# A change to a kernel

A Trainium2 kernel in Tile. Each change is traced through the code before it is run; then its result is given, and at the end why.

## The inputs

From the reference program:

~~~python
D_MODEL = 1024
BATCH = 1
SEQ = 256
DEPTH = 2
N_MEM = 256
N_Q_HEADS = 8
N_KV_HEADS = 2
HEAD_DIM = 64
Q_GROUP = N_Q_HEADS // N_KV_HEADS
WINDOW = 128
BLOCK = 128
ROT_DIM = HEAD_DIM // 4
ROPE_THETA = 500000.0
SSM_WIDTH = D_MODEL // 2
SSM_GROUP = 16
SSM_GROUPS = SSM_WIDTH // SSM_GROUP
SSM_STATE = 64
POOL_WINDOWS = (2, 4, 8, 16)
POOL_WIDTH = D_MODEL // 2
POOL_GROUP = POOL_WIDTH // len(POOL_WINDOWS)
X_HEADS = 4
X_HEAD_DIM = D_MODEL // X_HEADS
D_FF = 2816
N_EXPERTS = 8
TOP_K = 2
D_FF_EXPERT = 3584
N_BRANCHES = 3
Q_WIDTH = N_Q_HEADS * HEAD_DIM
KV_WIDTH = N_KV_HEADS * HEAD_DIM
ATTN_WIDTH = Q_WIDTH
SPLITS = (Q_WIDTH, Q_WIDTH + KV_WIDTH, Q_WIDTH + 2 * KV_WIDTH, Q_WIDTH + 2 * KV_WIDTH + SSM_WIDTH, Q_WIDTH + 2 * KV_WIDTH + SSM_WIDTH + POOL_WIDTH)
IN_WIDTH = SPLITS[-1] + N_BRANCHES * D_MODEL
DN_ALPHA = (2.0 * DEPTH) ** 0.25
DN_BETA = (8.0 * DEPTH) ** -0.25
N_DENSE = (DEPTH + 1) // 2
N_MOE = DEPTH // 2
LN_EPS = 1e-5
NEG_INF = -1e30
~~~

The reference program's inputs, by name, type and shape:

~~~text
x: float32 [1, 256, 1024]
mem: float32 [1, 256, 1024]
w_in: float32 [2, 1024, 4864]
b_gate: float32 [2, 3072]
attn_sinks: float32 [2, 8]
ssm_a_re: float32 [2, 32, 64]
ssm_a_im: float32 [2, 32, 64]
ssm_log_dt: float32 [2, 32]
ssm_b_re: float32 [2, 32, 64, 16]
ssm_b_im: float32 [2, 32, 64, 16]
ssm_c_re: float32 [2, 32, 16, 64]
ssm_c_im: float32 [2, 32, 16, 64]
ssm_d: float32 [2, 512]
ssm_w_glu: float32 [2, 512, 1024]
pool_w: float32 [2, 4, 128, 128]
pool_scale: float32 [2, 512]
w_br_attn: float32 [2, 512, 1024]
w_br_ssm: float32 [2, 512, 1024]
w_br_pool: float32 [2, 512, 1024]
w_o: float32 [2, 1024, 1024]
ln1_g: float32 [2, 1024]
ln1_b: float32 [2, 1024]
xa_wq: float32 [2, 1024, 1024]
xa_wkv: float32 [2, 1024, 2048]
xa_wo: float32 [2, 1024, 1024]
ln2_g: float32 [2, 1024]
ln2_b: float32 [2, 1024]
ffn_w_gu: float32 [1, 1024, 5632]
ffn_w_down: float32 [1, 2816, 1024]
moe_w_router: float32 [1, 1024, 8]
moe_b_router: float32 [1, 8]
moe_w_gu: float32 [1, 8, 1024, 7168]
moe_w_down: float32 [1, 8, 3584, 1024]
ln3_g: float32 [2, 1024]
ln3_b: float32 [2, 1024]
~~~

## The kernel

This version passes the check below. Parts that the changes do not touch are left out, as marked.

~~~python
import math
from contextlib import ExitStack
import numpy as np
import concourse.bass as bass
import concourse.tile as tile
from concourse import mybir
from concourse.bass import ds
from concourse._compat import with_exitstack
F32 = mybir.dt.float32
F32R = mybir.dt.float32r
I32 = mybir.dt.int32
AF = mybir.ActivationFunctionType
# ... lines 13 to 15 left out
P = 128
S = 256
D = 1024
KD = D // P
L = 2
CH = 2048
HC = 1024
# ... lines 23 to 25 left out
NT = 16
POOLW = (2, 4, 8, 16)
DFF = 2816
NFB = DFF // P
E = 8
# ... lines 31 to 52 left out
NCC = _o
# ... lines 54 to 75 left out
def _ws(w):
    k, n = w.shape
    a = w.reshape(k // P, P, n // P, P).transpose(1, 2, 0, 3).reshape(P, -1, CH)
    return a.transpose(1, 0, 2)
def _xs(w):
    k, n = w.shape
    a = w.reshape(k // P, P, n).transpose(1, 0, 2).reshape(P, -1, CH)
    return a.transpose(1, 0, 2)
def _pack_weights(d):
    out = []
    qperm = np.concatenate([np.concatenate([np.arange(HD) + HD * j, np.arange(HD) + HD * (4 + j)]) for j in range(4)])
    for l in range(L):
        w = d["w_in"][l]
        out.append(_ws(w[:, 768:1280]))
        out.append(_xs(w[:, 0:512][:, qperm]))
        out.append(_xs(w[:, 512:768]))
        out.append(_ws(w[:, 1280:1792]))
        wg = w[:, 1792:].reshape(D, 3, D)
        out.append(_ws(wg[:, 2]))
        out.append(_ws(d["w_br_pool"][l]))
        out.append(_ws(wg[:, 0]))
        out.append(_ws(wg[:, 1]))
        out.append(_ws(d["w_br_attn"][l][qperm]))
        wg = d["ssm_w_glu"][l].reshape(512, 2, 4, P).transpose(0, 2, 1, 3).reshape(512, 1024)
        out.append(_ws(wg))
# ... lines 101 to 108 stand in the diff
            out.append(_ws(wg))
            out.append(_xs(d["ffn_w_down"][0]))
    for e in range(E):
        wg = d["moe_w_gu"][0, e].reshape(KD, P, 2, NEB, 512).transpose(3, 2, 1, 0, 4)
        wg = wg.reshape(2 * NEB, P, KD, 512).reshape(2 * NEB, P, 2, CH).transpose(0, 2, 1, 3)
        out.append(wg.reshape(4 * NEB, P, CH))
        out.append(_xs(d["moe_w_down"][0, e]))
    return np.ascontiguousarray(np.concatenate(out, axis=0))
def _pack_params(d):
    r = np.zeros((L, P, NPC), np.float32)
    for l in range(L):
        def put(name, a):
            r[l, :, PC[name][0]:PC[name][1]] = a.reshape(P, -1)
        def st(a):
            return a.reshape(NT, P).T
        put("bg", d["b_gate"][l].reshape(24, P).T)
        put("psc", d["pool_scale"][l].reshape(4, P).T)
        put("dsk", d["ssm_d"][l].reshape(4, P).T)
        put("ar", st(d["ssm_a_re"][l]))
        put("ai", st(d["ssm_a_im"][l]))
        put("ldt", st(np.repeat(d["ssm_log_dt"][l][:, None], 64, axis=1)))
        put("snk", np.tile(d["attn_sinks"][l][None, :], (P, 1)))
        for nm, key, tr in (("bre", "ssm_b_re", False), ("bim", "ssm_b_im", False),
# ... lines 132 to 135 left out
            blk = np.zeros((NT, 2, 64, 2, 16), np.float32)
            a = a.reshape(NT, 2, 64, 16)
            blk[:, 0, :, 0] = a[:, 0]
            blk[:, 1, :, 1] = a[:, 1]
            put(nm, blk.reshape(NT, P, 32).transpose(1, 0, 2))
        put("pw", d["pool_w"][l].transpose(1, 0, 2))
    return r
# ... lines 143 to 162 stand in the diff
        if stop != "tap:" + name or lcur[0] != 0 or not cond:
            return
        n = int(np.prod(ap.shape[1:]))
        if ap.dtype != F32:
            ap = ap.bitcast(F32)
        dims = " ".join("abcd"[:len(ap.shape) - 1])
        if len(ap.shape) > 2:
            ap = ap.rearrange("p " + dims + " -> p (" + dims + ")")
# ... lines 171 to 177 stand in the diff
    cst = cp.tile([P, NCC], F32, name="cst")
    nc.sync.dma_start(cst, cst_in)
    def C(name):
        return cst[:, CC[name][0]:CC[name][1]]
    ident = C("id")
    def hi_of(dst, src, scale=1.0):
        A.activation(dst, src, AF.Copy, scale=scale)
    def lo_of(dst, src, hi):
        V.tensor_sub(dst, src, hi.bitcast(F32))
    pos = [0]
    def wnext(src=None):
        raw = fifo.tile([P, CH], F32, tag="raw", name="raw")
        if src is None:
            src = w_in[pos[0]]
            pos[0] += 1
        nc.sync.dma_start(raw, src)
        made = {}
        def get(c0, c1):
            h = c0 // HC
            if h not in made:
                hi = wsp.tile([P, HC], F32R, tag="whi", name="whi")
                lo = wsp.tile([P, HC], F32R, tag="wlo", name="wlo")
                r = raw[:, h * HC:(h + 1) * HC]
                hi_of(hi, r)
                lo_of(lo, r, hi)
                made[h] = (hi, lo)
            return [t[:, c0 - h * HC:c1 - h * HC] for t in made[h]]
        return get
    def mm3(ps, whi, wlo, xhi, xlo, first, last):
        T.matmul(ps, whi, xhi, start=first, stop=False)
        T.matmul(ps, whi, xlo, start=False, stop=False)
# ... lines 209 to 215 stand in the diff
        hi_of(hi, r3)
        lo_of(lo, r3, hi)
    def new_xt():
        return (xp.tile([P, KD, S], F32R, tag="xhi", name="xhi"),
                xp.tile([P, KD, S], F32R, tag="xlo", name="xlo"))
    def layer_norm(l, i, f, xt=True):
        with tc.tile_pool(name=f"ln{l}{i}", bufs=2, reuse_waits="tile") as lp:
            return layer_norm_in(l, i, f, xt, lp)
    def layer_norm_in(l, i, f, xt, lp):
        g = lp.tile([P, D], F32, name="lng", bufs=1)
        b = lp.tile([P, D], F32, name="lnb", bufs=1)
        nc.sync.dma_start(g, ln_in[l, 2 * i:2 * i + 1, :].to_broadcast([P, D]))
# ... lines 228 to 260 stand in the diff
    V.memset(halfpi, math.pi / 2)
    def ws_gemm(nob, kt, act, sink):
        per = 16 // kt
        w = None
        for ob in range(nob):
            if ob % per == 0:
                w = wnext()
            ps = psw.tile([P, 512], F32, tag="wk", name="ps")
# ... lines 269 to 272 left out
    def xs_step(accs, act, w, c0, k, nw, first, last):
        width = min(nw, 512)
        cols = [w(c0 + n * width, c0 + (n + 1) * width) for n in range(nw // width)]
        for m in range(2):
            ah = act[0][:, k, m * P:(m + 1) * P]
            al = act[1][:, k, m * P:(m + 1) * P]
            for n, (wh, wl) in enumerate(cols):
                T.matmul(accs[m][n], ah, wh, start=first, stop=False)
            for n, (wh, wl) in enumerate(cols):
                T.matmul(accs[m][n], ah, wl, start=False, stop=False)
            for n, (wh, wl) in enumerate(cols):
                T.matmul(accs[m][n], al, wh, start=False, stop=last)
    def xs_gemm(accs, act, kt, nw):
        w = None
        for k in range(kt):
            c0 = k * nw % CH
            if c0 == 0:
                w = wnext()
            xs_step(accs, act, w, c0, k, nw, k == 0, k == kt - 1)
# ... lines 292 to 303 stand in the diff
        V.scalar_tensor_tensor(r, n, -0.693359375, c, op0=ALU.mult, op1=ALU.add)
        V.scalar_tensor_tensor(r, n, 2.12194440e-4, r, op0=ALU.mult, op1=ALU.add)
        co = [1.0 / math.factorial(i) for i in range(9)]
        V.tensor_scalar(q, r, co[8], co[7], op0=ALU.mult, op1=ALU.add)
        for i in range(6, -1, -1):
            V.tensor_mul(q, q, r)
            V.tensor_scalar(q, q, co[i], None, op0=ALU.add)
# ... lines 311 to 317 stand in the diff
        return par
    def ssm_params(l, mp, par, b8, b4, b2):
        par2 = b8([P, NPC - NPK], F32, "par2")
        nc.sync.dma_start(par2, par_in[l, :, NPK:])
        def Q(name):
            if PC[name][0] < NPK:
# ... lines 324 to 338 stand in the diff
        V.scalar_tensor_tensor(rr, kk, -6.28125, th, op0=ALU.mult, op1=ALU.add)
        V.scalar_tensor_tensor(rr, kk, -0.0019350051879882812, rr, op0=ALU.mult, op1=ALU.add)
        V.scalar_tensor_tensor(rr, kk, -(TWO_PI - 6.28125 - 0.0019350051879882812), rr, op0=ALU.mult, op1=ALU.add)
        h, h2, sn, cs = t("s_h"), t("s_h2"), t("s_sn"), t("s_cs")
        V.tensor_scalar(h, rr, 0.5, None, op0=ALU.mult)
        V.tensor_mul(h2, h, h)
        sc = [(-1.0) ** i / math.factorial(2 * i + 1) for i in range(7)]
        cc = [(-1.0) ** i / math.factorial(2 * i) for i in range(8)]
        V.tensor_scalar(sn, h2, sc[6], sc[5], op0=ALU.mult, op1=ALU.add)
        for i in range(4, -1, -1):
            V.tensor_mul(sn, sn, h2)
            V.tensor_scalar(sn, sn, sc[i], None, op0=ALU.add)
        V.tensor_mul(sn, sn, h)
        V.tensor_scalar(cs, h2, cc[7], cc[6], op0=ALU.mult, op1=ALU.add)
# ... lines 353 to 355 left out
        are, aim, t1 = t("s_are"), t("s_aim"), t("s_t1")
        V.tensor_mul(aim, sn, cs)
        V.scalar_tensor_tensor(aim, aim, 2.0, r, op0=ALU.mult, op1=ALU.mult)
        V.tensor_mul(t1, sn, sn)
        V.tensor_scalar(t1, t1, -2.0, 1.0, op0=ALU.mult, op1=ALU.add)
        V.tensor_mul(are, t1, r)
        inv, num, fre, fim = t("s_inv"), t("s_num"), t("s_fre"), t("s_fim")
        V.tensor_mul(t1, Q("ar"), Q("ar"))
# ... lines 364 to 379 left out
        V.tensor_scalar(thi, tn, 65536.0, MAGIC, op0=ALU.mult, op1=ALU.add)
# ... lines 381 to 398 left out
        bt = []
        for i in range(4):
            ps = psa.tile([P, 512], F32, tag="acc", name="ps")
# ... lines 402 to 407 left out
        A.activation(nci.rearrange("p t c -> p (t c)"), Q("cim"), AF.Copy, scale=-1.0)
        cre = v3(Q("cre"))
        car = mp.tile([P, NT, 32], F32, name="car")
        nca = mp.tile([P, NT, 32], F32, name="nca")
        u = b2([P, NT, 32], "cm_u")
# ... lines 413 to 415 left out
        u = b2([P, NT, 32], "cm_u")
# ... lines 417 to 420 left out
        GP.memset(cb, 0.0)
        ps = psa.tile([P, 512], F32, tag="acc", name="ps")
        for i in range(NT):
            q, j = divmod(i, 4)
            o = ps[32 * j:32 * j + 32, 32 * q:32 * q + 32]
            T.matmul(o, bb[0][:, i, :], cre[:, i, :], start=True, stop=False, tile_position=(0, 32 * j))
            T.matmul(o, bb[1][:, i, :], nci[:, i, :], start=False, stop=True, tile_position=(0, 32 * j))
        for j in range(4):
            V.tensor_copy(cb[32 * j:32 * j + 32, :, 32 * j:32 * j + 32],
                          ps[32 * j:32 * j + 32, :P].rearrange("p (q c) -> p q c", q=4))
        bgh = mp.tile([P, 24], F32, name="bgh")
        V.tensor_scalar(bgh, Q("bg"), 0.5, None, op0=ALU.mult)
# ... lines 433 to 453 stand in the diff
            for m in range(2):
                A.copy(qkv[:, m, 0:512], accs[m][0])
                A.copy(qkv[:, m, 512:768], accs[m][1][:, :256])
                qk = qkv[:, m, 0:640].rearrange("p (h d) -> p h d", d=HD)
                t1, t2 = qk[:, :, 0:8], qk[:, :, 8:16]
                cs = C("cos")[:, m * 8:(m + 1) * 8].unsqueeze(1).to_broadcast([P, 10, 8])
                sn = C("sin")[:, m * 8:(m + 1) * 8].unsqueeze(1).to_broadcast([P, 10, 8])
                ra = wk2([P, 10, 8], "ra")
                rb = wk2([P, 10, 8], "rb")
                rc = wk2([P, 10, 8], "rc")
                V.tensor_mul(ra, t1, cs)
                V.tensor_mul(rb, t2, sn)
                V.tensor_sub(ra, ra, rb)
                V.tensor_mul(rb, t2, cs)
                V.tensor_mul(rc, t1, sn)
                V.tensor_add(t2, rb, rc)
                V.tensor_copy(t1, ra)
            up = b4([P, 4, S + 16], F32, "up")
            sa = b4([P, 4, S + 16], F32, "sa")
            sb = b4([P, 3, S + 16], F32, "sb")
            GP.memset(up[:, :, 0:16], 0.0)
            GP.memset(sa[:, :, 0:16], 0.0)
            GP.memset(sb[:, :, 0:16], 0.0)
            def up_sink(ob, ps):
                A.copy(up[:, ob, 16:], ps)
            ws_gemm(4, KD, xt, up_sink)
            V.tensor_add(sa[:, :, 16:], up[:, :, 16:], up[:, :, 15:S + 15])
            V.tensor_add(sb[:, :, 16:], sa[:, 1:4, 16:], sa[:, 1:4, 14:S + 14])
# ... lines 482 to 509 stand in the diff
            iota = C("iota")
            def ssm_half(hf):
                qs = (2 * hf, 2 * hf + 1)
                tabs = []
                for j in range(4):
                    ctab = wk.tile([P, 2, P], F32, tag="ctab", name="ctab", bufs=4)
                    stab = wk.tile([P, 2, P], F32, tag="stab", name="stab", bufs=4)
                    a = wk.tile([P, 2, P], F32, tag="ph_a", name="ph_a")
                    b = wk.tile([P, 2, P], F32, tag="ph_b", name="ph_b")
                    for tt, q in enumerate(qs):
                        GP.tensor_scalar(a[:, tt, :], iota, sp["thi"][:, 4 * q + j:4 * q + j + 1], None, op0=ALU.mult)
                    GP.tensor_scalar(b, a, MAGIC, MAGIC, op0=ALU.add, op1=ALU.subtract)
                    GP.tensor_sub(a, a, b)
                    for tt, q in enumerate(qs):
                        GP.tensor_scalar(b[:, tt, :], iota, sp["tlo"][:, 4 * q + j:4 * q + j + 1], None, op0=ALU.mult)
                    GP.tensor_add(a, a, b)
                    GP.tensor_scalar(b, a, MAGIC, MAGIC, op0=ALU.add, op1=ALU.subtract)
                    GP.tensor_sub(a, a, b)
                    A.activation(b, a, AF.Abs)
                    A.activation(stab, a, AF.Sin, scale=SIN_SCALE)
                    A.activation(ctab, b, AF.Sin, scale=-SIN_SCALE, bias=halfpi)
                    tabs.append((ctab, stab))
                    tap('ctab', ctab, hf == 0 and j == 0)
                    tap('stab', stab, hf == 0 and j == 0)
                sts = []
                for j in range(4):
                    ps = psa.tile([P, 512], F32, tag="acc", name="ps")
# ... lines 537 to 560 left out
                    sst = wk.tile([P, 2, 2, P + 1], F32, tag="sst", name="sst", bufs=4)
                    GP.memset(sst[:, :, :, 0:1], 0.0)
                    n1 = wk2([P, 2, 2, P], "sm1")
                    n2 = wk2([P, 2, 2, P], "sm2")
# ... lines 565 to 568 left out
                    sts.append(sst)
                for tt, q in enumerate(qs):
                    py = psa.tile([P, 512], F32, tag="acc", name="py")
                    T.matmul(py[:, :P], sp["cb"][:, q, :], us[:, q, 0, :], start=True, stop=False,
                             skip_group_check=True)
                    for c in range(2):
                        for par_ in range(2):
                            w = (sp["car"], sp["nca"], sp["cre"], sp["nci"])[2 * par_ + c]
# ... lines 577 to 580 left out
                    ysb = wk2([P, 2, P], "ysb")
                    V.scalar_tensor_tensor(ysb, us[:, q], Q("dsk")[:, q:q + 1],
                                           py[:, :S].rearrange("p (r j) -> p r j", r=2), op0=ALU.mult, op1=ALU.add)
                    A.activation(yg[:, q, :].rearrange("p (j r) -> p r j", r=2), ysb, AF.Gelu_apprx_tanh)
            for hf in range(2):
                ssm_half(hf)
# ... lines 587 to 593 stand in the diff
                    T.transpose(ps[:, j * P:(j + 1) * P], qkv[:, m, j * P:(j + 1) * P], ident)
                A.copy(qt[:, :, m * P:(m + 1) * P], ps.rearrange("p (j t) -> p j t", j=4))
            ps = psa.tile([P, 512], F32, tag="acc", name="ps")
# ... lines 597 to 604 stand in the diff
                nhb = 512 // kn
                pts = []
                for a in range(2):
                    s_sb = b4([P, 4, kn], F32, "att_s")
                    mx = sm.tile([P, 4], F32, tag="mx", name="mx")
                    for hb in range(4 // nhb):
                        ps = psa.tile([P, 512], F32, tag="acc", name="ps")
                        pv = ps.rearrange("p (h s) -> p h s", h=nhb)
                        for hh in range(nhb):
                            j = hb * nhb + hh
                            T.matmul(pv[:, hh, :], qt[64 * a:64 * a + 64, j, n * P:(n + 1) * P],
                                     kt_[64 * a:64 * a + 64, 0:kn], start=True, stop=True)
# ... lines 617 to 619 left out
                    snk = Q("snk")[:, 4 * a:4 * a + 4]
                    mm_ = sm.tile([P, 4], F32, tag="mm_", name="mm_")
                    nm = sm.tile([P, 4], F32, tag="nm", name="nm")
                    es_ = sm.tile([P, 4], F32, tag="es_", name="es_")
                    den = sm.tile([P, 4], F32, tag="den", name="den")
                    V.scalar_tensor_tensor(mm_, mx, 0.125, snk, op0=ALU.mult, op1=ALU.max)
                    V.tensor_scalar(nm, mm_, -1.0, None, op0=ALU.mult)
                    V.tensor_sub(es_, snk, mm_)
                    A.activation(es_, es_, AF.Exp)
# ... lines 629 to 633 left out
                    for h in range(4):
                        V.tensor_scalar(s_sb[:, h, :], s_sb[:, h, :], den[:, h:h + 1], None, op0=ALU.mult)
                    pt = b4([P, 4, n + 1, P], F32, "att_pt")
                    for hb in range(4 // nhb):
                        ps = psa.tile([P, 512], F32, tag="acc", name="ps")
                        for hh in range(nhb):
                            for b in range(n + 1):
                                c = (hh * (n + 1) + b) * P
                                T.transpose(ps[:, c:c + P], s_sb[:, hb * nhb + hh, b * P:(b + 1) * P], ident)
                        A.copy(pt[:, hb * nhb:(hb + 1) * nhb].rearrange("p h b t -> p (h b t)"), ps)
                    pts.append(pt)
                po = psa.tile([P, 512], F32, tag="acc", name="po")
                for a in range(2):
                    for j in range(4):
                        for b in range(n + 1):
                            T.matmul(po[64 * a:64 * a + 64, j * P:(j + 1) * P],
                                     qkv[:, b, 640 + 64 * a:640 + 64 * a + 64], pts[a][:, j, b, :],
                                     start=(b == 0), stop=(b == n))
                p3 = po.rearrange("p (j t) -> p j t", j=4)
                hi_of(o_hi[:, :, n * P:(n + 1) * P], p3)
                lo_of(o_lo[:, :, n * P:(n + 1) * P], p3, o_hi[:, :, n * P:(n + 1) * P])
# ... lines 655 to 660 stand in the diff
                    A.activation(gt[:, ob, :], ps, AF.Tanh, scale=0.5, bias=sp["bgh"][:, 8 * idx + ob:8 * idx + ob + 1])
                ws_gemm(8, KD, xt, sink)
                return gt
            def branch(gt, act, first):
                def sink(ob, ps):
# ... lines 666 to 672 stand in the diff
            gt = gates(2)
            mg = b8([P, 8, S], F32, "mg")
            branch(gt, (u_hi, u_lo), True)
# ... lines 676 to 697 stand in the diff
                                       op0=ALU.mult, op1=ALU.subtract)
            ws_gemm(8, 4, (y_hi, y_lo), glu_sink)
            branch(gt1, (h_hi, h_lo), False)
            tap('mg', mg)
            tap('hh', h_hi)
            g_hi = b8([P, 8, S], F32R, "g_hi")
            g_lo = b8([P, 8, S], F32R, "g_lo")
            for ob in range(8):
# ... lines 706 to 733 stand in the diff
                den = sm.tile([P, 4], F32, tag="xden", name="xden")
                for hb in range(2):
                    ps = psa.tile([P, 512], F32, tag="acc", name="ps")
                    pv = ps.rearrange("p (h s) -> p h s", h=2)
                    for hh in range(2):
                        h = 2 * hb + hh
                        for k in range(2):
                            T.matmul(pv[:, hh, :], qt[:, 2 * h + k, m * P:(m + 1) * P], kt_[:, 2 * h + k, :],
                                     start=(k == 0), stop=(k == 1))
                    V.tensor_reduce(mx[:, 2 * hb:2 * hb + 2], pv, axis=AX.X, op=ALU.max)
                    nm = sm.tile([P, 2], F32, tag="xnm", name="xnm")
                    V.tensor_scalar(nm, mx[:, 2 * hb:2 * hb + 2], -0.0625, None, op0=ALU.mult)
                    for hh in range(2):
                        h = 2 * hb + hh
                        A.activation(s_sb[:, h, :], pv[:, hh, :], AF.Exp, bias=nm[:, hh:hh + 1], scale=0.0625,
                                     accum_out=den[:, h:h + 1])
                V.reciprocal(den, den)
                for h in range(4):
                    V.tensor_scalar(s_sb[:, h, :], s_sb[:, h, :], den[:, h:h + 1], None, op0=ALU.mult)
                for b in range(2):
                    ps = psa.tile([P, 512], F32, tag="acc", name="ps")
# ... lines 755 to 762 stand in the diff
                for c in range(2):
                    for b in range(2):
                        T.matmul(pv[:, c, :], vv[:, b, (2 * h + c) * P:(2 * h + c + 1) * P], pt[:, b, h, :],
                                 start=(b == 0), stop=(b == 1))
                hs = o_hi[:, 2 * h:2 * h + 2, :]
                hi_of(hs, pv)
# ... lines 769 to 774 stand in the diff
            mp = es.enter_context(tc.tile_pool(name="ff", bufs=2, reuse_waits="tile"))
            base = pos[0]
# ... lines 777 to 783 stand in the diff
                act = hs.pop(i)
                for kk in range(2):
                    xs_step(accs, act, w, kk * D, kk, D, i == 0 and kk == 0, i == NFB // 2 - 1 and kk == 1)
            for hb in range(NFB):
                w = wnext(w_in[base + hb])
                ps = psw.tile([P, 512], F32, tag="wk", name="ps")
                for gu in range(2):
                    for k in range(KD):
                        c = (gu * KD + k) * P
                        mm3(ps[:, gu * S:(gu + 1) * S], *w(c, c + P), xt[0][:, k, :], xt[1][:, k, :],
                            k == 0, k == KD - 1)
                if hb % 2 == 0:
                    hh = mp.tile([P, 2, S], F32R, tag="hh", name="hh", bufs=3)
                    hl = mp.tile([P, 2, S], F32R, tag="hl", name="hl", bufs=3)
                    hs[hb // 2] = (hh, hl)
                hh, hl = hs[hb // 2]
                sl = mp.tile([P, S], F32, tag="sl", name="sl")
                A.activation(sl, ps[:, :S], AF.Silu)
                h = mp.tile([P, S], F32, tag="h", name="h")
                V.tensor_mul(h, sl, ps[:, S:])
                hi_of(hh[:, hb % 2, :], h)
                lo_of(hl[:, hb % 2, :], h, hh[:, hb % 2, :])
# ... lines 806 to 810 left out
    def moe(l, xt):
        with ExitStack() as es:
            mp = es.enter_context(tc.tile_pool(name="moe", bufs=1, reuse_waits="tile"))
            wk = es.enter_context(tc.tile_pool(name="moew", bufs=2, reuse_waits="tile"))
            psg = es.enter_context(tc.tile_pool(name="mpg", bufs=4, space=PSUM))
            psd = es.enter_context(tc.tile_pool(name="mpd", bufs=2, space=PSUM))
            pst = es.enter_context(tc.tile_pool(name="mpt", bufs=2, space=PSUM))
            wr = mp.tile([P, KD, E], F32, name="wr")
            nc.sync.dma_start(wr.rearrange("p k e -> p (k e)"), wr_in)
            br = mp.tile([P, E], F32, name="br")
# ... lines 821 to 834 left out
            sh = [P, 2, E]
            sh4 = [P, 2, E, E]
            def t(name, s=sh):
                return mp.tile(s, F32, name=name)
# ... lines 839 to 887 left out
            acc = mp.tile([P, 2, D], F32, name="macc")
            GP.memset(acc, 0.0)
            iota = C("iota")
            def prepare(slot_col):
# ... lines 892 to 900 left out
                for i, src in enumerate((xn_hi, xn_lo)):
                    for kq in range(2):
# ... lines 903 to 907 left out
                        dst = xg[i][:, 4 * kq:4 * kq + 4, :].rearrange("p k t -> p (k t)")
# ... lines 909 to 913 left out
            def gate_up(xg, src):
# ... lines 915 to 934 left out
                p3 = ps.rearrange("p (j t) -> p j t", j=4)
# ... lines 936 to 938 left out
            def down(pd, ht, nb, src):
                for c in range(2):
                    w = wnext(src(c))
                    for kk in range(2):
                        j = 2 * c + kk
                        st = nb == 0 and j == 0
# ... lines 945 to 950 left out
            def scatter(pd, pet, cw):
                y_hi = wk.tile([P, D], F32R, tag="myh", name="myh", bufs=1)
                y_lo = wk.tile([P, D], F32R, tag="myl", name="myl", bufs=1)
# ... lines 954 to 971 left out
            for e in range(E):
                xg, pet = nxt
                pd = None
                for nb in range(NEB):
# ... lines 976 to 981 left out
                    if nb == 0:
                        pd = [psd.tile([P, 512], F32, tag="dn", name="dn") for _ in range(2)]
# ... lines 984 to 992 left out
            with tc.If(n_max > P):
                with tc.For_i(0, E, 1) as i:
# ... lines 995 to 997 left out
                    s2 = wk.tile([P, 2, E], F32, tag="s2", name="s2", bufs=1)
                    c2 = wk.tile([P, 2, E], F32, tag="c2", name="c2", bufs=1)
                    se = wk.tile([P, 2], F32, tag="se", name="se", bufs=1)
                    ce = wk.tile([P, 2], F32, tag="ce", name="ce", bufs=1)
                    ohb = oh.unsqueeze(1).to_broadcast(sh)
# ... lines 1003 to 1008 left out
                    pd = [psd.tile([P, 512], F32, tag="dn", name="dn") for _ in range(2)]
                    for nb in range(NEB):
                        def src(off):
                            return lambda c: w_in[ds(base + off + c + i * NCE, 1)].rearrange("o p c -> (o p) c")
                        ht = gate_up(xg, src(4 * nb))
                        down(pd, ht, nb, src(4 * NEB + 2 * nb))
                    scatter(pd, pet, lambda m: ce[:, m:m + 1])
            layer_norm(l, 2, lambda m, n: acc[:, m, n * 512:(n + 1) * 512], xt=False)
            for m in range(2):
                nc.sync.dma_start(out[m * P:(m + 1) * P, :], x[:, m, :])
    dense = ExitStack()
# ... lines 1020 to 1026 stand in the diff
        dense.close()
    for l in range(L):
        lcur[0] = l
        if l == 0:
# ... lines 1031 to 1043 stand in the diff
            scp = tc.tile_pool(name="sc1", bufs=1, reuse_waits="tile")
            sc = scp.__enter__()
            xt, sp, par = ffn(l, xt, sc)
            if stop == "f0":
# ... lines 1048 to 1054 stand in the diff
    packed = _pack(inputs)
    nc = _bacc.Bacc("TRN2", target_bir_lowering=False, num_devices=1)
    arrays, args = {}, []
    for name in _INS:
        a = packed[name]
        arrays[f"in_{name}"] = a
        args.append(nc.dram_tensor(f"in_{name}", a.shape, mybir.dt.from_np(a.dtype), kind="ExternalInput").ap())
    args.append(nc.dram_tensor("out_0", (S, D), F32, kind="ExternalOutput").ap())
    with tile.TileContext(nc) as tc:
        tile_trunk(tc, *args)
    r = _run(nc, [arrays], core_ids=[0])
    return np.asarray(r.results[0]["out_0"]).reshape(1, S, D)
~~~

## The check

Each version is built for the chip and then run in the instruction-level simulator with its race detector on. The run must end, and the outputs must be finite and agree with the reference within bounds. A version can fail by a data race, a semaphore race, a deadlock, NaN or inf, wrong values, a read of memory that it has not written, or a refusal by the build. The simulator fills memory that was never written with NaN and refuses most reads of bytes that still belong to an earlier tile. Tile gives a tile its slot at its first write; tiles of one tag take their slots in the order in which the code first writes them, while other ready work may be reordered; a deadlock over slots is found when the kernel is built.

## Change 1, to the kernel above

~~~diff
--- before.py
+++ after.py
@@ -101,8 +101,9 @@
         out.append(_ws(d["w_br_ssm"][l]))
         out.append(_xs(d["w_o"][l]))
         out.append(_ws(d["xa_wkv"][l][:, :D]))
-        out.append(_xs(d["xa_wkv"][l][:, D:]))
         out.append(_ws(d["xa_wq"][l]))
+        out.append(_xs(d["xa_wkv"][l][:, D:D + 512]))
+        out.append(_xs(d["xa_wkv"][l][:, D + 512:]))
         out.append(_xs(d["xa_wo"][l]))
         if l == 0:
             wg = d["ffn_w_gu"][0].reshape(D, 2, NFB, P).transpose(0, 2, 1, 3).reshape(D, 2 * DFF)
@@ -143,20 +144,21 @@
 def _pack(inputs):
     d = {k: np.asarray(v) for k, v in inputs.items()}
     kt = lambda a: np.ascontiguousarray(a.reshape(S, KD, P).transpose(2, 1, 0).reshape(P, KD * S))
+    ln = np.stack([np.stack([d[f"ln{i}_{c}"][l] for i in (1, 2, 3) for c in "gb"]) for l in range(L)])
     return {
         "x": np.ascontiguousarray(d["x"][0].reshape(2, P, D).transpose(1, 0, 2).reshape(P, 2 * D)),
         "xt": kt(d["x"][0]),
         "memt": kt(d["mem"][0]),
         "w": _pack_weights(d),
         "par": _pack_params(d),
-        "ln": np.ascontiguousarray(np.stack([np.stack([d[f"ln{i}_{c}"][l] for i in (1, 2, 3) for c in "gb"])
-                                             for l in range(L)])),
+        "ln": np.ascontiguousarray(ln),
+        "lnt": np.ascontiguousarray(ln.reshape(L * 6, KD, P).transpose(2, 0, 1).reshape(P, L * 6 * KD)),
         "wr": np.ascontiguousarray(d["moe_w_router"][0].reshape(KD, P, E).transpose(1, 0, 2).reshape(P, KD * E)),
         "br": np.ascontiguousarray(np.tile(d["moe_b_router"][0][None, :], (P, 1))),
         "cst": _constants(),
     }
 @with_exitstack
-def tile_trunk(ctx, tc, x_in, xt_in, memt_in, w_in, par_in, ln_in, wr_in, br_in, cst_in, out, stop=None):
+def tile_trunk(ctx, tc, x_in, xt_in, memt_in, w_in, par_in, ln_in, lnt_in, wr_in, br_in, cst_in, out, stop=None):
     nc = tc.nc
     lcur = [0]
     def tap(name, ap, cond=True):
@@ -171,7 +173,7 @@
         nc.sync.dma_start(out.rearrange("(p r) d -> p (r d)", p=P)[:ap.shape[0], :n], ap)
     V, A, T, GP = nc.vector, nc.scalar, nc.tensor, nc.gpsimd
     cp = ctx.enter_context(tc.tile_pool(name="cp", bufs=1))
-    fifo = ctx.enter_context(tc.tile_pool(name="fifo", bufs=4))
+    fifo = ctx.enter_context(tc.tile_pool(name="fifo", bufs=3))
     wsp = ctx.enter_context(tc.tile_pool(name="wsp", bufs=3))
     xp = ctx.enter_context(tc.tile_pool(name="xp", bufs=1))
     sm = ctx.enter_context(tc.tile_pool(name="sm", bufs=2))
@@ -209,7 +211,7 @@
         T.matmul(ps, wlo, xhi, start=False, stop=last)
     x = xp.tile([P, 2, D], F32, name="x")
     nc.sync.dma_start(x.rearrange("p m d -> p (m d)"), x_in)
-    def split_dma(src, pool, hi, lo):
+    def split_dma(src, hi, lo):
         raw = fifo.tile([P, CH], F32, tag="raw", name="raw")
         nc.sync.dma_start(raw, src)
         r3 = raw.rearrange("p (k t) -> p k t", k=KD)
@@ -228,33 +230,47 @@
         nc.sync.dma_start(b, ln_in[l, 2 * i + 1:2 * i + 2, :].to_broadcast([P, D]))
         if xt:
             xhi, xlo = new_xt()
+        gt = lnt[:, l, 2 * i, :]
+        bt = lnt[:, l, 2 * i + 1, :]
+        ys = []
         for m in range(2):
             y = lp.tile([P, D], F32, tag="lny", name="lny")
+            ys.append(y)
+            st = sm.tile([P, 2, 6], F32, tag="bst", name="bst")
             for n in range(2):
                 V.scalar_tensor_tensor(y[:, n * 512:(n + 1) * 512], x[:, m, n * 512:(n + 1) * 512], ALPHA,
                                        f(m, n), op0=ALU.mult, op1=ALU.add)
-            st = sm.tile([P, 2, 6], F32, tag="bst", name="bst")
-            for n in range(2):
                 V.bn_stats(st[:, n, :], y[:, n * 512:(n + 1) * 512])
             mv = sm.tile([P, 2], F32, tag="bmv", name="bmv")
             V.bn_aggr(mv, st)
             rs = sm.tile([P, 1], F32, tag="brs", name="brs")
             ve = sm.tile([P, 1], F32, tag="bve", name="bve")
+            nb = sm.tile([P, 1], F32, tag="bnb", name="bnb")
             V.tensor_scalar(ve, mv[:, 1:2], EPS, None, op0=ALU.add)
             GP.tensor_tensor(rs, ve, mhalf, op=ALU.pow)
-            V.tensor_scalar(y, y, mv[:, 0:1], rs, op0=ALU.subtract, op1=ALU.mult)
-            V.tensor_mul(y, y, g)
-            V.tensor_add(x[:, m, :], y, b)
+            V.scalar_tensor_tensor(nb, mv[:, 0:1], -1.0, rs, op0=ALU.mult, op1=ALU.mult)
+            for n in range(2):
+                A.activation(y[:, n * 512:(n + 1) * 512], y[:, n * 512:(n + 1) * 512], AF.Identity, scale=rs, bias=nb)
             if xt:
                 for q in range(2):
                     pt = psa.tile([P, 512], F32, tag="acc", name="pt")
                     for k in range(4):
-                        T.transpose(pt[:, k * P:(k + 1) * P], x[:, m, (4 * q + k) * P:(4 * q + k + 1) * P], ident)
-                    p3 = pt.rearrange("p (k t) -> p k t", k=4)
+                        T.transpose(pt[:, k * P:(k + 1) * P], y[:, (4 * q + k) * P:(4 * q + k + 1) * P], ident)
+                    xf = lp.tile([P, 4, P], F32, tag="lnx", name="lnx")
+                    for k in range(4):
+                        kk = 4 * q + k
+                        A.activation(xf[:, k, :], pt[:, k * P:(k + 1) * P], AF.Identity, scale=gt[:, kk:kk + 1],
+                                     bias=bt[:, kk:kk + 1])
                     hs = xhi[:, 4 * q:4 * q + 4, m * P:(m + 1) * P]
-                    hi_of(hs, p3)
-                    lo_of(xlo[:, 4 * q:4 * q + 4, m * P:(m + 1) * P], p3, hs)
+                    hi_of(hs, xf)
+                    lo_of(xlo[:, 4 * q:4 * q + 4, m * P:(m + 1) * P], xf, hs)
+        E_ = GP if xt else V
+        for m in range(2):
+            E_.tensor_mul(ys[m], ys[m], g)
+            E_.tensor_add(x[:, m, :], ys[m], b)
         return (xhi, xlo) if xt else None
+    lnt = cp.tile([P, L, 6, KD], F32, name="lnt")
+    nc.sync.dma_start(lnt.rearrange("p l c k -> p (l c k)"), lnt_in)
     mhalf = cp.tile([P, 1], F32, name="mhalf")
     GP.memset(mhalf, -0.5)
     halfpi = cp.tile([P, 1], F32, name="halfpi")
@@ -292,12 +308,9 @@
     def acc4():
         t = [[psa.tile([P, 512], F32, tag="acc", name="acc") for _ in range(2)] for _ in range(2)]
         return t
-    def exact_exp(dst, src, shape, pool):
-        n = pool.tile(shape, F32, tag="ee_n", name="ee_n")
-        r = pool.tile(shape, F32, tag="ee_r", name="ee_r")
-        q = pool.tile(shape, F32, tag="ee_q", name="ee_q")
-        c = pool.tile(shape, F32, tag="ee_c", name="ee_c")
-        ni = pool.tile(shape, I32, tag="ee_i", name="ee_i")
+    def exact_exp(dst, src, t):
+        n, r, q, c, w = (t() for _ in range(5))
+        ni = w.bitcast(I32)
         V.tensor_scalar(c, src, -104.0, 89.0, op0=ALU.max, op1=ALU.min)
         V.tensor_scalar(n, c, 1.4426950408889634, MAGIC, op0=ALU.mult, op1=ALU.add)
         V.tensor_scalar(n, n, MAGIC, None, op0=ALU.subtract)
@@ -311,7 +324,7 @@
         V.tensor_scalar(n, n, 127.0, 0.0, op0=ALU.add, op1=ALU.max)
         V.tensor_scalar(n, n, 255.0, 8388608.0, op0=ALU.min, op1=ALU.mult)
         V.tensor_copy(ni, n)
-        V.tensor_mul(dst, q, ni.bitcast(F32))
+        V.tensor_mul(dst, q, w)
     def load_par(l, mp):
         par = mp.tile([P, NPK], F32, name="par")
         nc.sync.dma_start(par, par_in[l, :, 0:NPK])
@@ -324,15 +337,18 @@
                 return par[:, PC[name][0]:PC[name][1]]
             return par2[:, PC[name][0] - NPK:PC[name][1] - NPK]
         sh = [P, NT]
-        def t(name):
-            return mp.tile(sh, F32, name=name)
+        tmps = b8([P, 40, NT], F32, "tmps")
+        ntmp = [0]
+        def t(name=None):
+            ntmp[0] += 1
+            return tmps[:, ntmp[0] - 1, :]
         dt = t("s_dt")
-        exact_exp(dt, Q("ldt"), sh, mp)
+        exact_exp(dt, Q("ldt"), t)
         er, th = t("s_er"), t("s_th")
         V.tensor_mul(er, dt, Q("ar"))
         V.tensor_mul(th, dt, Q("ai"))
         r = t("s_r")
-        exact_exp(r, er, sh, mp)
+        exact_exp(r, er, t)
         kk, rr = t("s_k"), t("s_rr")
         V.tensor_scalar(kk, th, 1.0 / TWO_PI, MAGIC, op0=ALU.mult, op1=ALU.add)
         V.tensor_scalar(kk, kk, MAGIC, None, op0=ALU.subtract)
@@ -433,21 +449,26 @@
         return dict(bgh=bgh, r2=r2, thi=thi, tlo=tlo, bt=bt, cre=cre, nci=nci, car=car, nca=nca, cb=cb)
     def mixer(l, xt, sc, sp, par):
         with ExitStack() as es:
-            mp = es.enter_context(tc.tile_pool(name=f"mp{l}", bufs=1, reuse_waits="tile"))
+            wb = es.enter_context(tc.tile_pool(name=f"wb{l}", bufs=1, reuse_waits="tile"))
+            wag = tc.tile_pool(name=f"wa{l}", bufs=2, reuse_waits="tile", side="right")
+            wk = wag.__enter__()
             def Q(name):
                 return par[:, PC[name][0]:PC[name][1]]
-            wk = es.enter_context(tc.tile_pool(name=f"mw{l}", bufs=2, reuse_waits="tile"))
             def b4(shape, dt, name):
-                return wk.tile(shape, dt, tag="b4", name=name, bufs=9)
+                return wk.tile(shape, dt, tag="b4", name=name, bufs=5)
+            def act(shape, dt, name):
+                return wb.tile(shape, dt, tag="act", name=name, bufs=5)
             def b8(shape, dt, name):
-                return wk.tile(shape, dt, tag="b8", name=name, bufs=3)
+                return wb.tile(shape, dt, tag="b8", name=name, bufs=3)
             def wk2(shape, name):
-                return wk.tile(shape, F32, tag="t2", name=name, bufs=5)
+                return wk.tile(shape, F32, tag="t2", name=name, bufs=4)
+            def wk1(name):
+                return wb.tile([P, S], F32, tag="t1", name=name, bufs=4)
             us = b4([P, 4, 2, P], F32, "us")
             def us_sink(ob, ps):
                 V.tensor_copy(us[:, ob], ps.rearrange("p (j r) -> p r j", r=2))
             ws_gemm(4, KD, xt, us_sink)
-            qkv = mp.tile([P, 2, 768], F32, name="qkv")
+            qkv = wk.tile([P, 2, 768], F32, name="qkv", bufs=1)
             accs = acc4()
             xs_gemm([[accs[m][0]] for m in range(2)], xt, KD, 512)
             xs_gemm([[accs[m][1][:, :256]] for m in range(2)], xt, KD, 256)
@@ -482,28 +503,26 @@
             V.tensor_add(sa[:, 2:4, 16:], sb[:, 1:3, 16:], sb[:, 1:3, 12:S + 12])
             V.tensor_add(sb[:, 2:3, 16:], sa[:, 3:4, 16:], sa[:, 3:4, 8:S + 8])
             fin = [sa[:, 0], sb[:, 0], sa[:, 2], sb[:, 2]]
-            pd = b4([P, 4, S], F32, "pd")
             inv = C("inv").rearrange("p (g t) -> p g t", g=4)
             for g in range(4):
-                V.scalar_tensor_tensor(pd[:, g, 16:], fin[g][:, 32:], 1.0 / POOLW[g], up[:, g, 32:],
-                                       op0=ALU.mult, op1=ALU.subtract)
                 hd = wk2([P, 16], "hd")
                 V.tensor_mul(hd, fin[g][:, 16:32], inv[:, g, :])
-                V.tensor_sub(pd[:, g, 0:16], hd, up[:, g, 16:32])
-            u_hi = b4([P, 4, S], F32R, "u_hi")
-            u_lo = b4([P, 4, S], F32R, "u_lo")
+                V.tensor_sub(up[:, g, 16:32], hd, up[:, g, 16:32])
+                V.scalar_tensor_tensor(up[:, g, 32:], fin[g][:, 32:], 1.0 / POOLW[g], up[:, g, 32:],
+                                       op0=ALU.mult, op1=ALU.subtract)
+            u_hi = act([P, 4, S], F32R, "u_hi")
+            u_lo = act([P, 4, S], F32R, "u_lo")
             for g in range(4):
                 ps = psa.tile([P, 512], F32, tag="acc", name="ps")
-                T.matmul(ps[:, :S], Q("pw")[:, g * P:(g + 1) * P], pd[:, g, :], start=True, stop=True)
+                T.matmul(ps[:, :S], Q("pw")[:, g * P:(g + 1) * P], up[:, g, 16:], start=True, stop=True)
                 pcs = Q("psc")[:, g:g + 1]
                 A.activation(u_hi[:, g, :], ps[:, :S], AF.Copy, scale=pcs)
                 V.scalar_tensor_tensor(u_lo[:, g, :], ps[:, :S], pcs, u_hi[:, g, :].bitcast(F32),
                                        op0=ALU.mult, op1=ALU.subtract)
             tap('uh', u_hi)
-            tap('pd', pd)
             if sp is None:
                 sp = ssm_params(l, sc, par, b8, b4, wk2)
-            yg = b4([P, 4, S], F32, "yg")
+            yg = act([P, 4, S], F32, "yg")
             tap('r2', sp['r2'])
             tap('thi', sp['thi'])
             tap('tlo', sp['tlo'])
@@ -587,7 +606,7 @@
             tap('yg', yg)
             tap('us', us)
             qt = b4([P, 4, S], F32, "qt")
-            kt_ = mp.tile([P, S], F32, name="kt_")
+            kt_ = wk.tile([P, S], F32, name="kt_", bufs=1)
             for m in range(2):
                 ps = psa.tile([P, 512], F32, tag="acc", name="ps")
                 for j in range(4):
@@ -597,8 +616,8 @@
             for m in range(2):
                 T.transpose(ps[:, m * P:(m + 1) * P], qkv[:, m, 512:640], ident)
             A.copy(kt_, ps[:, :S])
-            o_hi = b4([P, 4, S], F32R, "o_hi")
-            o_lo = b4([P, 4, S], F32R, "o_lo")
+            o_hi = act([P, 4, S], F32R, "o_hi")
+            o_lo = act([P, 4, S], F32R, "o_lo")
             for n in range(2):
                 kn = P * (n + 1)
                 msk = C("m0") if n == 0 else C("m1")
@@ -655,6 +674,7 @@
             tap('oh', o_hi)
             tap('ol', o_lo)
             tap('qkv', qkv)
+            wag.__exit__(None, None, None)
             def gates(idx):
                 gt = b8([P, 8, S], F32, "gate")
                 def sink(ob, ps):
@@ -666,7 +686,7 @@
                     if first:
                         V.scalar_tensor_tensor(mg[:, ob, :], gt[:, ob, :], 1.0, ps, op0=ALU.add, op1=ALU.mult)
                     else:
-                        t = wk2([P, S], "brt")
+                        t = wk1("brt")
                         V.scalar_tensor_tensor(t, gt[:, ob, :], 1.0, ps, op0=ALU.add, op1=ALU.mult)
                         V.tensor_add(mg[:, ob, :], mg[:, ob, :], t)
                 ws_gemm(8, 4, act, sink)
@@ -676,22 +696,22 @@
             gt = gates(0)
             gt1 = gates(1)
             branch(gt, (o_hi, o_lo), False)
-            y_hi = b4([P, 4, S], F32R, "y_hi")
-            y_lo = b4([P, 4, S], F32R, "y_lo")
+            y_hi = act([P, 4, S], F32R, "y_hi")
+            y_lo = act([P, 4, S], F32R, "y_lo")
             for q in range(4):
                 hi_of(y_hi[:, q, :], yg[:, q, :])
                 lo_of(y_lo[:, q, :], yg[:, q, :], y_hi[:, q, :])
-            h_hi = b4([P, 4, S], F32R, "h_hi")
-            h_lo = b4([P, 4, S], F32R, "h_lo")
+            h_hi = act([P, 4, S], F32R, "h_hi")
+            h_lo = act([P, 4, S], F32R, "h_lo")
             hold = []
             def glu_sink(ob, ps):
                 if ob % 2 == 0:
                     hold.append(ps)
                     return
                 j = ob // 2
-                th = wk2([P, S], "glt")
+                th = wk1("glt")
                 A.activation(th, ps, AF.Tanh, scale=0.5)
-                gv = wk2([P, S], "glv")
+                gv = wk1("glv")
                 V.scalar_tensor_tensor(gv, th, 1.0, hold.pop(), op0=ALU.add, op1=ALU.mult)
                 hi_of(h_hi[:, j, :], gv, 0.5)
                 V.scalar_tensor_tensor(h_lo[:, j, :], gv, 0.5, h_hi[:, j, :].bitcast(F32),
@@ -706,28 +726,22 @@
                 hi_of(g_hi[:, ob, :], mg[:, ob, :], 0.5)
                 V.scalar_tensor_tensor(g_lo[:, ob, :], mg[:, ob, :], 0.5, g_hi[:, ob, :].bitcast(F32),
                                        op0=ALU.mult, op1=ALU.subtract)
+            kvg = tc.tile_pool(name=f"kv{l}", bufs=1, reuse_waits="tile", side="right")
+            kv = kvg.__enter__()
+            m_hi = kv.tile([P, KD, S], F32R, name="m_hi")
+            m_lo = kv.tile([P, KD, S], F32R, name="m_lo")
+            split_dma(memt_in, m_hi, m_lo)
             accs = acc4()
             xs_gemm(accs, (g_hi, g_lo), KD, D)
-        return layer_norm(l, 0, lambda m, n: accs[m][n])
-    def cross(l, get_xt):
+        return layer_norm(l, 0, lambda m, n: accs[m][n]), kvg, kv, m_hi, m_lo
+    def cross(l, xt, kvg, mp, m_hi, m_lo):
         with ExitStack() as es:
-            mp = es.enter_context(tc.tile_pool(name=f"xa{l}", bufs=1, reuse_waits="tile"))
             wk = es.enter_context(tc.tile_pool(name=f"xw{l}", bufs=2, reuse_waits="tile"))
-            m_hi = mp.tile([P, KD, S], F32R, name="m_hi")
-            m_lo = mp.tile([P, KD, S], F32R, name="m_lo")
-            split_dma(memt_in, mp, m_hi, m_lo)
             kt_ = mp.tile([P, KD, S], F32, name="xkt")
             ws_gemm(8, KD, (m_hi, m_lo), lambda ob, ps: A.copy(kt_[:, ob, :], ps))
-            vv = mp.tile([P, 2, D], F32, name="xvv")
-            accs = acc4()
-            xs_gemm(accs, (m_hi, m_lo), KD, D)
-            for m in range(2):
-                for n in range(2):
-                    A.copy(vv[:, m, n * 512:(n + 1) * 512], accs[m][n])
-            xt = get_xt()
-            qt = mp.tile([P, KD, S], F32, name="xqt")
+            qt = wk.tile([P, KD, S], F32, name="xqt", bufs=1)
             ws_gemm(8, KD, xt, lambda ob, ps: A.copy(qt[:, ob, :], ps))
-            pt = mp.tile([P, 2, 4, S], F32, name="xpt")
+            pt = wk.tile([P, 2, 4, S], F32, name="xpt", bufs=1)
             for m in range(2):
                 s_sb = wk.tile([P, 4, S], F32, tag="xs", name="xs")
                 mx = sm.tile([P, 4], F32, tag="xmx", name="xmx")
@@ -755,8 +769,14 @@
                     for h in range(4):
                         T.transpose(ps[:, h * P:(h + 1) * P], s_sb[:, h, b * P:(b + 1) * P], ident)
                     A.copy(pt[:, b, :, m * P:(m + 1) * P], ps.rearrange("p (h t) -> p h t", h=4))
-            o_hi = mp.tile([P, KD, S], F32R, name="xo_hi")
-            o_lo = mp.tile([P, KD, S], F32R, name="xo_lo")
+            vv = mp.tile([P, 2, D], F32, name="xvv")
+            for n in range(2):
+                va = [psa.tile([P, 512], F32, tag="acc", name="acc") for _ in range(2)]
+                xs_gemm([[va[0]], [va[1]]], (m_hi, m_lo), KD, 512)
+                for m in range(2):
+                    A.copy(vv[:, m, n * 512:(n + 1) * 512], va[m])
+            o_hi = wk.tile([P, KD, S], F32R, name="xo_hi", bufs=1)
+            o_lo = wk.tile([P, KD, S], F32R, name="xo_lo", bufs=1)
             for h in range(4):
                 ps = psa.tile([P, 512], F32, tag="acc", name="ps")
                 pv = ps.rearrange("p (c t) -> p c t", c=2)
@@ -769,6 +789,7 @@
                 lo_of(o_lo[:, 2 * h:2 * h + 2, :], pv, hs)
             accs = acc4()
             xs_gemm(accs, (o_hi, o_lo), KD, D)
+        kvg.__exit__(None, None, None)
         return layer_norm(l, 1, lambda m, n: accs[m][n])
     def ffn(l, xt, sc):
         with ExitStack() as es:
@@ -777,7 +798,7 @@
             accs = acc4()
             hs = {}
             par = load_par(l + 1, sc)
-            sp = ssm_params(l + 1, sc, par, *[lambda sh, *a, i=i: mp.tile(sh, F32, tag=f"sp{i}", name=a[-1], bufs=(1, 4, 1)[i])
+            sp = ssm_params(l + 1, sc, par, *[lambda sh, *a, i=i: mp.tile(sh, F32, tag=f"sp{i}", name=a[-1], bufs=(2, 4, 1)[i])
                                          for i in range(3)])
             def down(i):
                 w = wnext(w_in[base + NFB + i])
@@ -1020,7 +1041,7 @@
     psa = dense.enter_context(tc.tile_pool(name="psa", bufs=5, space=PSUM))
     psw = dense.enter_context(tc.tile_pool(name="psw", bufs=3, space=PSUM))
     xt = new_xt()
-    split_dma(xt_in, xp, *xt)
+    split_dma(xt_in, *xt)
     def finish():
         for m in range(2):
             nc.sync.dma_start(out[m * P:(m + 1) * P, :], x[:, m, :])
@@ -1031,13 +1052,15 @@
             scp = tc.tile_pool(name="sc0", bufs=1, reuse_waits="tile")
             sc, sp = scp.__enter__(), None
             par = load_par(0, sc)
-        xt = mixer(l, xt, sc, sp, par)
+        xt, *kv = mixer(l, xt, sc, sp, par)
         scp.__exit__(None, None, None)
         if (stop or "").startswith("tap:"):
+            kv[0].__exit__(None, None, None)
             return dense.close()
         if stop == f"m{l}":
+            kv[0].__exit__(None, None, None)
             return finish()
-        xt = cross(l, lambda: xt)
+        xt = cross(l, xt, *kv)
         if stop == f"c{l}":
             return finish()
         if l == 0:
@@ -1048,7 +1071,7 @@
                 return finish()
     dense.close()
     moe(L - 1, xt)
-_INS = ["x", "xt", "memt", "w", "par", "ln", "wr", "br", "cst"]
+_INS = ["x", "xt", "memt", "w", "par", "ln", "lnt", "wr", "br", "cst"]
 def kernel(**inputs):
     import concourse.bacc as _bacc
     from concourse.bass_utils import run_bass_kernel_spmd as _run
~~~

### Trace

1. Inventory of the diff. `_pack_weights`: V weights become two 512-column `_xs` pieces after `xa_wq`. `_pack`: new `lnt`. `fifo` goes from 4 to 3 slots. `split_dma` loses an argument. `layer_norm_in`: statistics interleaved, normalisation on ScalarE, transposes of `y`, new tile `lnx`, affine of `x` delayed onto GpSimd. `exact_exp` and `t()` take temporaries from `tmps`. Mixer: pools `wb` (left) and `wa` (right), tags `act` 5, `b4` 9 to 5, `t2` 5 to 4, `t1` 4; `pd` is folded into `up`. Pool `kv` is opened on the right in the mixer and closed in `cross`. `cross`: K, Q, scores, then V by halves. `ffn`: `sp0` gets 2 slots. The driver passes the new tuple.

2. Does the weight stream match consumption? The mixer order is untouched. `cross` reads `ws_gemm(8, KD, m)`, with per = 2 and so 4 chunks: `xa_wkv[:, :D]`. Then comes `ws_gemm(8, KD, xt)`, 4 chunks: `xa_wq`. Then V runs with nw=512: c0 = k*512 % 2048, zero at k=0 and k=4, so 2 chunks per half. `_xs` of a 1024x512 matrix gives P x 4096, two chunks of 2048, with k=0 at 0, k=3 at 1536 and k=4 at 0 of the next. `xs_step` has width 512 and one column entry, and `accs[m][0]` is `va[m]`. The total is 4+4+2+2 against the former 4+4+4, so `base = pos[0]` in `ffn` is unchanged. The order agrees.

3. Is `lnt` laid out as read? `ln` is [L,6,D]; reshaped to (12,8,128) and transposed (2,0,1), column (l*6+c)*8+k holds feature k*128+p. `lnt[:, l, 2*i, :]` is gamma and `2*i+1` beta, since the stack runs i, then "gb". Transposed block 4q+k has features on partitions, so `gt[:, kk:kk+1]` with kk=4q+k is right. `_INS` and the signature both place lnt after ln. The closure name is bound and its DMA traced before the first call.

4. Layer norm arithmetic. nb = mean * -1 * rs; Identity(rs*y + nb) = (y-mean)*rs. `rs`, `nb` are [P,1] fp32 SBUF operands, and the Trainium skill's ScalarE page allows per-partition pointer scale and bias. `bn_stats` on half n follows the write of that half. The transposes read y, and the later GP multiply overwrites y in place; Tile's access history supplies that WAR. `lny` has 2 slots and both `ys` stay live, exactly two. GP operands `ys`, `g`, `b`, `x` are all SBUF. Each `x[:, m, :]` is read before it is rewritten. `lnx` has two 2 KiB slots, each written by four activations covering all 512 elements, so nothing is unwritten.

5. PSUM in the norm: four `acc` slots hold the accumulators and the fifth serves the first `pt`. In `cross` V holds two of five slots and they are copied out before the next half allocates.

6. Can `b4` with 5 slots deadlock? First writes: us, up, sa, sb take 4. In layer 0 `ssm_params` draws more while us is live. `ffn` runs the same function with 4 slots of that tag, so at most 4 need coexist, and us + 4 = 5. The last reader of sa/sb is the pooling finish, and of up the `pw` matmuls; all are traced before `ssm_params` and write only `act` tiles. Then qt enters; with us dead after `ssm_half`, qt, s0, pt0, s1, pt1 make five. For n=1, `s_sb` needs an old score slot, whose readers are finished transposes. No wait points forward.

7. `act` with 5: u_hi, u_lo, yg, o_hi, o_lo fill it. y_hi and y_lo can take the slots of u_hi and u_lo, released by `branch(gt, (u_hi, u_lo), True)`, earlier. h_hi and h_lo then need two of the slots of yg, o_hi and o_lo, released by the copies of yg into y_hi and y_lo and by the branch on gate 0, also earlier. `b8` with 3: par2, tmps, gate2; mg and gate0 take the first two; gate1 takes gate2's; g_hi and g_lo take gate0's and gate1's while mg lives. `t1` holds brt, or glt plus glv, within 4. `t2` needs ra, rb, rc = 3 in rotary, sm1 and sm2 later; the omitted scan lines may request more, but show no named live set.

8. Pooling in place: `hd` is made from fin and inv, then up[16:32] = hd - up, then up[32:] = fin/w - up. fin lies in sa and sb, already complete. `up[:, g, 16:]` has 256 columns, fully written. Values equal the former pd.

9. `exact_exp`: five distinct slices per call; `ni = w.bitcast(I32)` is a same-width view, and `w` read in the multiply sees the bytes written by `tensor_copy(ni, n)`. Counted temporaries: dt 1, exp 5, er and th 2, r 1, exp 5, kk and rr 2, four for sine, three, four: 27 of 40. Thirteen remain for omitted lines.

10. Do results of `t()` outlive the scratch tile? In `ffn`, tmps lies in pool `ff`, which closes before mixer 1, while `sp["thi"]`, `sp["tlo"]` and `r2` are read there. If thi is allocated by `t(...)`, layer 1 reads a tile of a closed pool. The allocating lines (364 to 379, 381 to 398) are left out. The visible scratch names all carry the prefix `s_`, and the visible persistent ones (car, nca, bgh) come from `mp.tile`. This stays open; it is the main risk.

11. `sp0` with 2 slots holds par2 and tmps together, both needed at once; one slot would have locked, two serve.

12. Pool lifetimes: `wag` exits after attention; later code uses only wb, sc and sp, with `yg`, `o_hi`, `o_lo` in wb. `kvg` is on the right, so closing wb, the norm pool and sc on the left keeps the stack order. m_hi and m_lo live there until `cross` has done K and V. The vv, xkt tiles join the same pool, and `kvg.__exit__` follows the last matmul of `cross`.

13. Space: mixer tags b4, b8, act, t2, t1, qkv and kt_ go from 81152 to 86272 bytes, growth 5120, against 8192 returned by fifo and the scratch tiles leaving sc. `fifo` with 3: each consumer holds one raw tile at a time, and `split_dma` takes one briefly.

14. Weighing: packing, slot orders, operands and pool nesting all close on printed lines. The riskiest new access is `sp["thi"]` in layer 1. The naming convention suggests persistent allocation through `mp.tile`, but no printed line proves it. The closest slot count, us plus four in `b4`, closes on the `(2, 4, 1)` tuple. The forecast is a pass with moderate confidence.

Verdict before the run: it passes the check (chance of passing: 70 in 100).

### Result

The version passed the check.

## Why change 1 passed

A near version deadlocked:

~~~text
DeadlockException: Deadlock detected!
Tile sst_6899 (needed by I-6900, InstMemset from kernel.py::581) is waiting for a slot of tag 'sst' (without tag= or offset=, a tile's tag is its name) of pool 'wa1' (bufs=4); all of that tag's slots are held by sst_6681, sst_6709, sst_6737, sst_6765.
Tile tmps_4011 (needed by I-4012, InstTensorScalarPtr from kernel.py::314) is waiting for a slot of tag 'sp0' of pool 'ff' (bufs=1); all of that tag's slots are held by par2_4009.
[cut]
~~~

From that version to this one:

~~~diff
--- before.py
+++ after.py
@@ -799,5 +799,5 @@
             hs = {}
             par = load_par(l + 1, sc)
-            sp = ssm_params(l + 1, sc, par, *[lambda sh, *a, i=i: mp.tile(sh, F32, tag=f"sp{i}", name=a[-1], bufs=(1, 4, 1)[i])
+            sp = ssm_params(l + 1, sc, par, *[lambda sh, *a, i=i: mp.tile(sh, F32, tag=f"sp{i}", name=a[-1], bufs=(2, 4, 1)[i])
                                          for i in range(3)])
             def down(i):
~~~

The easiest place to break is the scratch that `ssm_params` now takes through `b8`. `par2 = b8(...)` is written by a DMA. `tmps = b8([P, 40, NT], F32, "tmps")` is asked for while `par2` is still needed by every `Q(...)` whose offset is at least `NPK`; the offsets are left out, so which names these are is not printed.

In `ffn`, `b8` is the lambda with i=0, so both tiles carry tag `sp0` of pool `ff`. The line `bufs=(2, 4, 1)[i]` gives that tag two slots, one for each tile. In layer 0 the mixer's own `b8` has three.

The near version's only difference is `(1, 4, 1)`. Its message says `tmps_4011` waits for a slot of `sp0` (bufs=1), held by `par2_4009`. The slot is freed only after the last read of `par2`. No `Q(...)` read is printed before the `tmps` line, and the first one after it, `exact_exp(dt, Q("ldt"), t)`, already writes its results into `tmps`; a read of `par2` that needs such results cannot run before `tmps` has its slot.

The message's first entry, `sst_6899` in `wa1`, is likely a consequence: the layer-1 matmuls that read the held `sst` tiles also need `sp["cb"]`, `sp["car"]` and others, which that blocked call produces.

The rule comes from the message and from Tile's slot model: when all of a tag's slots are held, the tag's next tile waits until a slot's tile has no users left.

On a chip. No chip run of this version is shown, and a pass in the simulator leaves that open.

The trace in hindsight. Step 11 decided it: the near run shows "one slot would have locked", and the pass shows "two serve".

Step 6 is false in "write only `act` tiles": the pooling finish writes `hd` (tag `t2`) and `up` itself, and the `pw` matmuls write PSUM. Step 1 is too broad in "affine of `x` delayed onto GpSimd": `E_ = GP if xt else V` leaves it on VectorE in the last norm. Step 12 is false in "later code uses only wb, sc and sp": the mixer then also uses `xt`, `fifo`, PSUM and the new `kv` pool.

The counts of 27 temporaries, 81152 and 86272 bytes hold. Step 13 did not add up the `kv` pool; the accepted build settles space.

Steps 6, 9 and 10 rested partly on left-out lines. The pass settles, for the simulator, the open doubt of step 10 on `thi` and `tlo`, the `b4` slot count and the 40 temporaries.

To carry over. When separate tiles are folded into one scratch tile drawn from a caller's allocator, check at every call site that its tag has a slot for each tile live at once, here `par2` and `tmps`.
